# A change to a kernel

A Trainium2 kernel in Tile. Each change is traced through the code before it is run; then its result is given, and at the end why.

## The inputs

From the reference program:

~~~python
D_MODEL = 1024
BATCH = 1
SEQ = 256
DEPTH = 2
GRID_W = 64
CTX_LEN = 256
MLA_HEADS = 8
Q_LORA = 256
KV_LORA = 128
NOPE_DIM = 64
ROPE_DIM = 32
V_DIM = 64
ROPE_THETA = 10000.0
Q_BLOCK = 128
SSD_HEADS = 8
SSD_HEAD_DIM = 64
SSD_INNER = SSD_HEADS * SSD_HEAD_DIM
SSD_GROUPS = 2
SSD_STATE = 64
CONV_W = 5
CHUNK = 128
MLA_COLS = Q_LORA + KV_LORA + ROPE_DIM
XBC_DIM = SSD_INNER + 2 * SSD_GROUPS * SSD_STATE
SSD_COLS = SSD_INNER + XBC_DIM + 2 * SSD_HEADS
IN_COLS = MLA_COLS + SSD_COLS
MIX_WIDTH = MLA_HEADS * V_DIM + SSD_INNER
N_GROUPS = 4
EXPERTS_PER_GROUP = 8
N_EXPERTS = N_GROUPS * EXPERTS_PER_GROUP
TOP_K_INNER = 2
EXPERT_FF = 256
EPS = 1e-6
kernel_name = "hybrid_mla_ssd_hmoe_prefix_dit"
~~~

The reference program's inputs, by name, type and shape:

~~~text
x: float32 [1, 256, 1024]
c: float32 [1, 1024]
ctx: float32 [1, 256, 1024]
c_ctx: float32 [1024]
w_mod: float32 [2, 1024, 6144]
b_mod: float32 [2, 6144]
norm1_g: float32 [2, 1024]
norm2_g: float32 [2, 1024]
w_in: float32 [2, 1024, 1712]
q_norm_g: float32 [2, 256]
w_qb: float32 [2, 256, 768]
kv_norm_g: float32 [2, 128]
w_kvb: float32 [2, 128, 1024]
conv_w: float32 [2, 5, 768]
conv_b: float32 [2, 768]
a_log: float32 [2, 2, 8]
dt_bias: float32 [2, 2, 8]
d_skip: float32 [2, 8]
ssd_norm_g: float32 [2, 512]
w_out: float32 [2, 1024, 1024]
router_w1: float32 [2, 1024, 4]
router_b1: float32 [2, 4]
router_w2: float32 [2, 1024, 32]
router_b2: float32 [2, 32]
w_gate: float32 [2, 32, 1024, 256]
w_up: float32 [2, 32, 1024, 256]
w_down: float32 [2, 32, 256, 1024]
final_g: float32 [1024]
~~~

## The kernel

This version passes the check below. Parts that the changes do not touch are left out, as marked.

~~~python
import concourse.bass as bass
import concourse.tile as tile
from concourse import mybir
F32 = mybir.dt.float32
F32R = mybir.dt.float32r
I32 = mybir.dt.int32
AF = mybir.ActivationFunctionType
ALU = mybir.AluOpType
AX = mybir.AxisListType
PSUM = bass.MemoryType.PSUM
DRAM = bass.MemoryType.DRAM
D = 1024
EPS = 1e-6
ATT_SCALE = 96.0 ** -0.5
NE = 32
CAPS = (64, 32)
RING = 1
WHB = 4
BIG_BUFS = 10
LOOK = 3
BIG = 1.0e30
LOAD_TAGS = ("RBBBBBBBBWWWWBB", "RBBBBBBWWWWBBBB")
RAW = ("RRRBRRR", "RBBRRRR")
H2M = "AVAV"
H2A = "GGGGVVVV"
LTG = ("GV", "GV")
WG = ("GV", "GV")
MG = ("GV", "GV")
XKEY = ("gu", 0, 0)
AHEAD = ((1, "B", 1, 0), (3, "B", 2, 0), (3, "B", 3, 0))
SMALL = ({2: 'ccxx', 3: 'pppq', 4: 'yyqj', 8: 'mmMM'}, {4: 'pppq', 7: 'yyqj', 6: 'MMlk', 10: 'saom', 12: 'ccxx', 16: 'XYUZ'})
EARLY = 5
QUARTER = {"c": ("cv", 2), "x": ("xw", 2), "p": ("p", 3), "t": ("pT", 2), "y": ("yt", 2), "j": ("jk", 1), "q": ("xp", 2),
           "b": ("bm", 2), "m": ("sml", 2), "M": ("M", 4), "h": ("hx", 1)}
MTAGS = ("pppt", "tyyx")
MSMALL = 5
MBULK = (1, 0, 1, 0, 1, 0, 1, 0, 1, 0, 0, 0, 0, 0)
WOB = ("WWWW", "WWWW")
FB = (99, 5)
BMK = 6
LATE = ((15, 16, 17), (16,))
PINM = (False, True)
AH = (3, 2)
LK = (0, 1, 3, 6)
WK = 5
GB = 0
OE = "VVVVGGGG"
PIN0 = True
HB = "GV"
TK = (-1, -1, -1, -1, 0, 1, 2, 3)
EADD = ("GGGGGGGG", "GGGG")
SPOS = (13, 12)
ET = mybir.EngineType
TAIL_ENG = {ET.PE, ET.DVE, ET.Activation, ET.Pool}
FIN_ENG = {ET.PE, ET.DVE, ET.Activation, ET.Pool}
ME = {ET.PE}
MODS = (((0, 1), (0, 2), (1, 0)), ((1, 1), (1, 2)))
ATT_W = (70.0, 45.0)
SSD_W = (28.0, 15.0)
MOD_W = (28.0, 18.0)
CPK = {}
_o = 0
for _n, _w in (("n1g", 16), ("qg", 4), ("kvg", 2), ("ssg", 8), ("cw", 60), ("cb", 12), ("bsh", 16), ("bsc", 16)):
    CPK[_n] = (_o, _w)
    _o += _w
CPK_W = _o
KC = {}
_o = 0
for _n, _w in (("ident", 128), ("sel", 2), ("iota", 128), ("rope", 512), ("ropc", 2),
               ("tok", 4), ("le", 128), ("ge", 128), ("kcos", 64), ("ksin", 64)):
    KC[_n] = (_o, _w)
    _o += _w
KC_W = _o
KC_A = KC["kcos"][0]
RPK_W = 152
def _tile_kernel(tc, A, out, dbg=None):
    nc = tc.nc
    pin = tc.keep_in_program_order
    V, S, G, T = nc.vector, nc.scalar, nc.gpsimd, nc.tensor
    from contextlib import ExitStack, nullcontext
    es = ExitStack()
    cp = es.enter_context(tc.tile_pool(name="const", bufs=1))
    P = es.enter_context(tc.tile_pool(name="main", bufs=1))
    psB = es.enter_context(tc.tile_pool(name="psB", bufs=2, space=PSUM))
    psC = es.enter_context(tc.tile_pool(name="psC", bufs=2, space=PSUM))
    psY = es.enter_context(tc.tile_pool(name="psY", bufs=1, space=PSUM))
    psT = es.enter_context(tc.tile_pool(name="psT", bufs=2, space=PSUM))
    psM = es.enter_context(tc.tile_pool(name="psM", bufs=1, space=PSUM))
    dp = es.enter_context(tc.tile_pool(name="dram", bufs=1, space=DRAM))
    def bk():
        return psB.tile([128, 512], F32, tag="bk", name="bk")
    def sc():
        return psC.tile([128, 512], F32, tag="sc", name="sc")
    def py_():
        return psY.tile([128, 512], F32, tag="py", name="py")
    def tp():
        return psT.tile([128, 512], F32, tag="tp", name="tp")
    def md_():
        return psM.tile([128, 512], F32, tag="md", name="md")
    def big(name, dt=F32):
        return P.tile([128, 2048], dt, tag="big", name=name, bufs=BIG_BUFS)
    def wh(name, dt=F32):
        return P.tile([128, 2048], dt, tag="wh", name=name, bufs=WHB)
    def ringt():
        return P.tile([128, 2048], F32, tag="ring", name="ring", bufs=RING)
    def tw(tag, bufs, name, dt=F32):
        return P.tile([128, 512], dt, tag=tag, name=name, bufs=bufs)
    def t4(name):
        return P.tile([128, D], F32, tag="t4", name=name, bufs=2)
    def sm(shape, tag, bufs=1, dt=F32):
        return P.tile(shape, dt, tag=tag, name=tag, bufs=bufs)
    pinned = [False]
    def rload(src, shape, t=None, after=None):
        n = 1
        for s in shape[1:]:
            n *= s
        v = (wh("wl") if t is None else t)[:, :n]
        if after is not None:
            V.tensor_copy(v[:, 0:1], after)
        d = nc.sync.dma_start(v, src)
        if pinned[0]:
            pin(d)
        if len(shape) == 3:
            v = v.rearrange("p (a b) -> p a b", a=shape[1])
        return v
    def dump(name, ap):
        if dbg is not None and name in dbg:
            nc.gpsimd.dma_start(dbg[name], ap)
    xs = cp.tile([128, 4, D], F32, name="xs")
    kc = cp.tile([128, KC_A + 256], F32, name="kc")
    kd = cp.tile([128, KC_W - KC_A + CPK_W + RPK_W + 128], F32, name="kd")
# ... lines 132 to 135 left out
    ke = cp.tile([128, 544], F32, name="ke")
    rw, ones, rM = ke[:, 0:288].rearrange("p (k e) -> p k e", k=8), ke[:, 288:416], ke[:, 416:544].rearrange("p (t e) -> p t e", t=4)
    cc = cp.tile([128, 8, 2], F32, name="cc")
    csT = kc[:, KC_A:KC_A + 256].rearrange("p (k m) -> p k m", k=8)
    mhalf = cp.tile([128, 8], F32, name="mhalf")
    rev = cp.tile([128, 32], F32, name="rev")
    revb = cp.tile([128, 4], F32, name="revb")
# ... lines 143 to 145 left out
    for t in range(4):
        nc.sync.dma_start(xs[:, t], A["xin"][t])
    V.memset(csT, 0.0)
    V.memset(mhalf, -0.5)
    V.memset(ones, 1.0)
    for g in range(4):
        G.memset(revb[:, g:g + 1], (4 - g) * BIG)
    def kcs(n):
        o, w = KC[n]
        return kd[:, o - KC_A:o - KC_A + w] if o >= KC_A else kc[:, o:o + w]
    def cps(n, l):
        o, w = CPK[n]
        return cpk[:, o + l * (w // 2):o + (l + 1) * (w // 2)]
    ident, le, ge, iota = kcs("ident"), kcs("le"), kcs("ge"), kcs("iota")
    rope = kcs("rope").rearrange("p (a t) -> p a t", a=2)
    ropc = kcs("ropc")
    rws = {}
    kcos = kcs("kcos").rearrange("p (a t) -> p a t", a=2)
    ksin = kcs("ksin").rearrange("p (a t) -> p a t", a=2)
    S.activation(csT[:, :, 0:2], cc, AF.Silu)
    def late_consts(after):
        V.tensor_copy(kc[:, 130:131], after)
        V.tensor_copy(rpk[:, 0, 0:1], after)
        rws[0] = rw
        V.tensor_copy(kd[:, 0:1], after)
        V.tensor_copy(rws[0][:, 0, 0:1], after)
        nc.sync.dma_start(kc[:, 130:KC_A], A["kc"][:, 130:KC_A])
        nc.sync.dma_start(kd[:, 0:kd_c], A["kc"][:, KC_A:])
        nc.sync.dma_start(rpk.rearrange("p l c -> p (l c)"), A["rpk"].to_broadcast([128, 152]))
        nc.sync.dma_start(rws[0], A["rw"][0])
    def rstd_of(ss, n, dim, r=None):
        if r is None:
            r = P.tile([128, 8], F32, tag="rstd", name="rstd", bufs=4)[:, :n]
        G.tensor_scalar(r, ss, 1.0 / dim, EPS, op0=ALU.mult, op1=ALU.add)
        G.tensor_tensor(r, r, mhalf[:, :n], op=ALU.pow)
        return r
    modd = {}
    modT = {}
    def mod_norm1(l, pre=()):
        a1 = cp.tile([128, 2, 8], F32, tag="a1", name="a1", bufs=2)
        b1 = cp.tile([128, 2, 8], F32, tag="b1", name="b1", bufs=2)
        modT[l, "a1"], modT[l, "b1"] = a1, b1
        for b in range(8):
            w = pre[b] if b < len(pre) else rload(A["wm0"][l, b], [128, 8, 256], big("wm") if pre else None)
            pm = md_()
            for k in range(8):
                g = k % 4
                T.matmul(pm[32 * g:32 * g + 32, 0:256], csT[:, k, :], w[:, k], start=(k < 4), stop=(k >= 4))
            mr = tw("bm", 2, "mr")[:, 0:256]
            V.tensor_copy(mr, pm[:, 0:256])
            yield 0.9
            pt = tp()
            for s in range(2):
                T.matmul(pt[:, 2 * s:2 * s + 2], mr[:, s * 128:(s + 1) * 128], kcs("sel"), start=True, stop=True)
            V.tensor_scalar(b1[:, :, b], pt[:, 0:2], cps("bsh", l)[:, b:b + 1], None, op0=ALU.add)
            V.tensor_scalar(a1[:, :, b], pt[:, 2:4], cps("bsc", l)[:, b:b + 1], 1.0, op0=ALU.add, op1=ALU.add)
            V.tensor_scalar(a1[:, :, b], a1[:, :, b], cps("n1g", l)[:, b:b + 1], None, op0=ALU.mult)
            yield 0.1
    def qload(src, tags, after=None):
        q = []
        for n, a in enumerate(tags):
            if a == "o":
                t = kcs("rope")
            elif a == "k":
                t = kd[:, 0:512]
            elif a == "w":
                t = ke[:, 0:512]
            elif a == "l":
                t = kc[:, KC["le"][0]:KC["le"][0] + 512]
            elif a in "XYUZ":
                t = xs[:, a in "XY", (a in "YZ") * 512:(a in "YZ") * 512 + 512]
            elif a == "s":
                t2 = sm([128, D], "sact")
                t = t2[:, 0:512]
            elif a == "a":
                t = t2[:, 512:1024]
            else:
                tag, bufs = QUARTER[a]
                t = P.tile([128, 520], F32, tag=tag, name="we", bufs=bufs)[:, 0:512] if a == "q" else tw(tag, bufs, "we")
            if after is not None:
                G.tensor_copy(t[:, 0:1], after)
            nc.sync.dma_start(t, src[:, n * 512:(n + 1) * 512])
            q.append(t)
        return q
    nmod = [0]
    ahead = {}
    def load_ahead(l, point):
        for p, tag, e, h in AHEAD if l else ():
            if p == point:
                v = rload(A["wgu"][1, e, h], [128, 4, 512], {"R": ringt, "B": lambda: big("we"), "W": lambda: wh("we")}[tag]())
                ahead["gu", e, h] = [v[:, n] for n in range(4)]
    def mod_group(l, i, pre=()):
# ... lines 238 to 240 left out
        pm = md_()
        q = {}
        def chunk(k, ahead=False):
            if k not in q and k < 8:
                src = A["wmod"][l, i - 1, k]
                if k < len(pre):
                    q[k] = [pre[k][:, g * 512:(g + 1) * 512] for g in range(4)]
                elif l and nmod[0] < MSMALL:
                    q[k] = qload(src, MTAGS[k % 2])
                    nmod[0] += 1
                elif not ahead:
                    w = rload(src, [128, 2048])
                    q[k] = [w[:, g * 512:(g + 1) * 512] for g in range(4)]
            return q.get(k)
        for k in range(8):
# ... lines 256 to 265 left out
            w = chunk(k)
            chunk(k + 1, True)
            for g in range(4):
                T.matmul(pm[32 * g:32 * g + 32, :], csT[:, k, :], w[g],
                         start=(k == 0), stop=(k == 7))
            yield 0.94
        mr = bm
        V.tensor_tensor(mr, pm, bm, op=ALU.add)
        if i == 2:
            V.scalar_tensor_tensor(mr[0:64], mr[0:64], 1.0, n2[0:64], op0=ALU.add, op1=ALU.mult)
        dt_ = dp.tile([128, 512], F32, tag=f"modd{l}{i}", name=f"modd{l}{i}")
# ... lines 277 to 284 left out
        d = cp.tile([128, 2, 8], F32, tag=nm, name=nm)
        modT[l, nm] = d
# ... lines 287 to 289 left out
    def mod_bcast(l, name, who, dst):
        i, sec = {"g1": (1, 0), "sh2": (1, 1), "a2": (2, 0), "g2": (2, 1)}[name]
        a = 64 * sec + who
        nc.gpsimd.dma_start(dst.rearrange("p (a b) -> p a b", a=2),
                            modd[l, i][a:a + 33:32, :].unsqueeze(0).to_broadcast([128, 2, 512]))
        return dst
    h2d = {}
    fin = {}
    def weave(*streams):
        live = [[g, 0.0, w] for g, w in streams]
        while live:
            cur = min(live, key=lambda e: e[1] / e[2])
            try:
                cur[1] += next(cur[0])
            except StopIteration:
                live.remove(cur)
    def drain(g):
        for _ in g:
            pass
    def take(g, n):
        for _ in range(n):
            next(g, None)
    def chain(*gens):
        for g in gens:
            yield from g
    def heads(ap):
        return ap.rearrange("p (h d) -> p h d", h=8)
    def hb(ap8):
        return ap8.unsqueeze(2).to_broadcast([128, 8, 64])
    def mixer(l):
# ... lines 320 to 330 left out
        def loads(n, after=None):
            while len(wraw) < min(n, 7):
                i = len(wraw)
                wraw.append(rload(wsrc[i], [128, wlen[i]], big("wr") if RAW[l][i] == "B" else ringt(), after))
        def split(hi, lo, src, eng=V):
            S.activation(hi, src, AF.Copy)
            eng.tensor_tensor(lo, src, hi.bitcast(F32), op=ALU.subtract)
        def split_next(engs=(V, V)):
            n = len(wspl)
            w = wlen[n] // 2
            h_, l_ = wh("wh", F32R), wh("wl", F32R)
            for c in range(2):
                p = slice(c * w, (c + 1) * w)
                split(h_[:, p], l_[:, p], wraw[n][:, p], engs[c])
            wspl.append((h_[:, 0:2 * w], l_[:, 0:2 * w]))
        def weights(i):
            loads(i + 2)
            while len(wspl) < min(i + 2 - (i == 0), 7):
                split_next()
                loads(len(wspl) + 1)
            return wspl[i]
        def mm3(o, a, b, start, stop):
            T.matmul(o, a[0], b[0], start=start, stop=False)
            T.matmul(o, a[0], b[1], start=False, stop=False)
            T.matmul(o, a[1], b[0], start=False, stop=stop)
# ... lines 356 to 377 left out
        def lows():
            hLt = [big("hL", F32R).rearrange("p (k t) -> p k t", k=4) for _ in range(2)]
            hL.extend(hLt[k // 4][:, k % 4] for k in range(8))
        def transp(k, keep=None):
            pt = tp() if keep is None else keep
            for t in range(4):
                T.transpose(pt[:, t * 128:(t + 1) * 128], xn[t][:, k * 128:(k + 1) * 128], ident)
            if keep is not None:
                return pt
            if l == 0:
                S.activation(hT[k], pt, AF.Copy)
            else:
                modulate(k, pt)
        def modulate(k, src):
            a1, b1 = modT[l, "a1"], modT[l, "b1"]
            h = hT[k] if l == 0 else tw("M", 4, "hf")
            S.activation(h[:, 0:256], src[:, 0:256], AF.Identity, bias=b1[:, 1, k:k + 1], scale=a1[:, 1, k:k + 1])
            V.tensor_scalar(h[:, 256:512], src[:, 256:512], a1[:, 0, k:k + 1], b1[:, 0, k:k + 1],
                            op0=ALU.mult, op1=ALU.add)
            dump(f"hT{l}_{k}", h)
            split(hH[k], hL[k], h)
# ... lines 399 to 407 left out
            def more(n):
                while len(pre) < min(n, 8):
                    pre.append(rload(A["wm0"][0, len(pre)], [128, 8, 256], big("wm")))
# ... lines 411 to 422 left out
        else:
# ... lines 424 to 430 left out
            def turn(k, t):
                if t == 0:
                    pk[k] = tp()
                T.transpose(pk[k][:, t * 128:(t + 1) * 128], xn[t][:, k * 128:(k + 1) * 128], ident)
            def scale(t, eng, h=None):
                c = slice(0, D) if h is None else slice(h * 512, (h + 1) * 512)
                if eng is V:
                    V.tensor_scalar(xn[t][:, c], xs[:, t, c], rx[:, t], None, op0=ALU.mult)
                else:
                    S.activation(xn[t][:, c], xs[:, t, c], AF.Copy, scale=rx[:, t])
# ... lines 441 to 491 left out
        def hs_(k, sl):
            return hH[k][:, sl], hL[k][:, sl]
# ... lines 494 to 512 left out
        def g_xbc(order):
            w = None
            for blk in order:
# ... lines 516 to 524 left out
                xp = P.tile([128, 520], F32, tag="xp", name="xp", bufs=2).rearrange("p (a t) -> p a t", a=2)
# ... lines 526 to 555 left out
        def g_z():
            z_ = big("zt") if ctx_out else kvqa[:, 1024:2048]
            zts.append(z_.rearrange("p (t c) -> p t c", t=len(qtiles)))
            for s in range(2):
                w = [w.rearrange("p (k c) -> p k c", k=8) for w in weights(5 + s)]
                for t in qtiles:
                    pm = bk()
                    for k in range(8):
                        mm3(pm[:, 0:256], hs_(k, slice(t * 128, (t + 1) * 128)), [v[:, k] for v in w], k == 0, k == 7)
                    S.activation(zts[0][:, t - qtiles[0], s * 256:(s + 1) * 256], pm[:, 0:256], AF.Silu)
                    yield 2.6
# ... lines 567 to 607 left out
        sact = sm([128, D], "sact")
        spt, act = sact[:, 0:512], sact[:, 512:1024]
        def cut(src, o, n, pat=None, **kw):
            v = src[:, o:o + n]
            return v if pat is None else v.rearrange(pat, **kw)
# ... lines 613 to 653 left out
        def g_k():
            kTt = big("kT").rearrange("p (i e t) -> p i e t", i=2, e=2)
            kTs.extend(kTt[:, i] for i in range(2))
            vts.append(big("vt").rearrange("p (t c) -> p t c", t=4))
            for i in range(2):
                S.activation(kTs[i][64:128, 0, :], krT[64:128], AF.Copy)
                V.tensor_copy(kTs[i][0:64, 1, :], krT[0:64])
            yield 0.0
        def g_v():
            for t in range(4):
                pm = bk()
                T.matmul(pm, kvaT[:, t * 128:(t + 1) * 128], wkv[:, 512:1024], start=True, stop=True)
                S.activation(vts[0][:, t], pm, AF.Copy)
                yield 0.86
        oTs = []
        def otile(i, t):
            p = t // 2 if l == 0 else 0
            while len(oTs) <= p:
                oTs.append(big("oT"))
            return oTs[p].rearrange("p (k t) -> p k t", k=8)[:, 4 * i:4 * i + 4, (t % 2) * 128:(t % 2 + 1) * 128]
# ... lines 674 to 689 left out
        def scores(kq, t, e):
            kT, qT = kq
            nk = 256 if t < 2 else 512
            pm = sc()
            T.matmul(pm[:, 0:nk], qT[:, e, t * 128:(t + 1) * 128], kT[:, e, 0:nk], start=True, stop=True)
            mx = sm([128, 4], "mx", 4)
            V.reduce_max(mx[:, 1:2], pm[:, 0:nk], axis=AX.X, negate=True)
            p = tw("p", 3, "p")
            S.activation(p[:, 0:nk], pm[:, 0:nk], AF.Exp, bias=mx[:, 1:2], accum_out=mx[:, 2:3])
            V.reciprocal(mx[:, 3:4], mx[:, 2:3])
            V.tensor_scalar(p[:, 0:nk], p[:, 0:nk], mx[:, 3:4], None, op0=ALU.mult)
            return p
        def flip(t, p):
            nk = 256 if t < 2 else 512
            pt = tp()
            for k in range(nk // 128):
                T.transpose(pt[:, k * 128:(k + 1) * 128], p[:, k * 128:(k + 1) * 128], ident)
            pT = tw("pT", 2, "pT")
            S.activation(pT[:, 0:nk], pt[:, 0:nk], AF.Copy)
            return pT
        def attend(a, t, e, pT, py):
            h = 2 * a + e
            nk = 256 if t < 2 else 512
            for k in range(nk // 128):
                T.matmul(py[e * 64:(e + 1) * 64, 0:128], vts[0][:, k, h * 64:(h + 1) * 64], pT[:, k * 128:(k + 1) * 128],
                         start=(k == 0), stop=(k == nk // 128 - 1))
# ... lines 716 to 751 left out
        def g_dt():
# ... lines 753 to 780 left out
            ad = dp.tile([4, 16, 128], F32, tag=f"ad{l}", name=f"ad{l}")
# ... lines 782 to 820 left out
        def g_ssd():
# ... lines 822 to 824 left out
            for t in qtiles:
# ... lines 826 to 845 left out
                    (G if LTG[l][g] == "G" else V).tensor_tensor(Lt, fb[:, 4 * g:4 * g + 4],
                                    acs[:, 0, t, 4 * g:4 * g + 4].unsqueeze(2).to_broadcast([128, 4, 128]), op=ALU.subtract)
# ... lines 848 to 859 left out
                    (G if MG[l][g] == "G" else V).tensor_tensor(w_, w_, Lt, op=ALU.mult)
                    Ms[g] = w_
                    yield 0.1
                for d in range(2):
                    if (d, t) not in hprev:
                        continue
                    hp = hprev[d, t]
                    pi = bk()
                    for g in range(2):
                        T.matmul(pi[:, g * 256:(g + 1) * 256], cB[:, g, tk], hp, start=True, stop=True)
                    yi = P.tile([128, 520], F32, tag="xp", name="yi", bufs=2)[:, 0:512]
                    V.tensor_tensor(heads(yi), heads(pi), hb(eac[:, 0, t, 8 * d:8 * d + 8]), op=ALU.mult)
                    G.tensor_tensor(yt, yt, yi, op=ALU.add)
                    yield 0.86
                py = bk()
                for h in range(8):
                    T.matmul(py[:, h * 64:(h + 1) * 64], Ms[h // 4][:, h % 4], xt[:, t, h * 64:(h + 1) * 64], start=True, stop=True)
                V.tensor_tensor(yt, yt, py, op=ALU.add)
                V.tensor_tensor(yt, yt, zt[:, t - qtiles[0]], op=ALU.mult)
# ... lines 879 to 881 left out
                ry = rstd_of(sy, 1, 512)
                S.activation(yt, yt, AF.Copy, scale=ry)
                yield 1.75
                yield 0.01
# ... lines 886 to 888 left out
                for b in range(4):
                    V.tensor_scalar(otile(1, t)[:, b], pt[:, b * 128:(b + 1) * 128], cps("ssg", l)[:, b:b + 1], None, op0=ALU.mult)
                yield 0.44
        bulk = chain(g_xbc((4, 5, 0, 1, 2, 3)), g_z())
        take(bulk, 2)
        load_ahead(l, 2)
        drain(g_prep())
        load_ahead(l, 1)
        for n, _ in enumerate(bulk):
            if l:
                take(mods, MBULK[n])
        load_ahead(l, 0)
        wkv = rload(A["wkvb"][l], [128, 1024])
        wq = rload(A["wqb"][l], [128, 2, 1024])
        drain(g_k())
        drain(g_v())
        load_ahead(l, 3)
        weave((g_att(), ATT_W[l]), (g_ssd(), SSD_W[l]), (mods, MOD_W[l]))
        return [o.rearrange("p (k t) -> p k t", k=8) for o in oTs]
    def route_out(l, oT):
        qt = [0, 1, 2, 3] if l == 0 else [2, 3]
        nT = len(qt)
        tq = slice(qt[0], 4)
        cap = CAPS[l]
        per = 128 // cap
        whos = (1, 0) if l == 0 else (0,)
        q0 = qt[0] * 128
        nq = nT * 128
        if l == 0:
            h2d[l] = dp.tile([nT * 128, D], F32, tag=f"h2d{l}", name=f"h2d{l}")
        pairs = ((0, 1), (2, 3)) if l == 0 else ((2, 3),)
        wo = {}
        for hf in range(2):
            for b in range(2):
                wo[b, hf] = rload(A["wout"][l, b, hf], [128, 4, 512], big("wo") if WOB[l][2 * hf + b] == "B" else wh("wo"))
        R = {}
        R["lg"] = sm([128, 4, 36], "lg")
        R["m1"] = sm([128, 4, 1], "m1")
        R["v8"] = sm([128, 4, 8], "v8")
        R["k8"] = sm([128, 4, 8], "k8")
        R["key"] = sm([128, 4, 32], "key")
        R["M"] = rM
        R["pk"] = sm([128, 4, 2], "pk")
        R["sA"] = sm([128, 32], "sA")
        R["rv"] = tw("hx", 1, "rv").rearrange("p (t k c e) -> p t k c e", t=4, k=2, c=2)
        if l:
            R["sid"] = sm([128, 2, 2, 8], "sid")
            boff = sm([128, 8], "boff")
            V.tensor_scalar(boff, iota[:, 0:8], -128.0, 32.0 * cap, op0=ALU.mult, op1=ALU.add)
        ca, cz = tw("bm", 2, "ca"), tw("bm", 2, "cz")
        lm = ca[:, 0:128].rearrange("p (t e) -> p t e", t=4)
        tt = ca[:, 128:256].rearrange("p (t e) -> p t e", t=4)
        t4_ = ca[:, 256:272].rearrange("p (t e) -> p t e", t=4)
        cbs = cz[:, 0:144].rearrange("p (t e) -> p t e", t=4)
# ... lines 943 to 945 left out
        for who in whos:
            rwp[who] = tw("sml", 2, "rwp")[:, 0:288].rearrange("p (k e) -> p k e", k=8)
            V.tensor_tensor(rwp[who], rws[l], modT[l, "a2"][:, who].unsqueeze(2).to_broadcast([128, 8, 36]), op=ALU.mult)
            pr = md_()
            for k in range(8):
                T.matmul(pr[:, 0:36], modT[l, "sh2"][:, who, k:k + 1].to_broadcast([128, 128]), rws[l][:, k],
                         start=(k == 0), stop=(k == 7))
            V.tensor_tensor(cbs[:, 2 - 2 * who:4 - 2 * who] if who == 0 else cbs[:, 0:2],
                            pr[:, 0:36].unsqueeze(1).to_broadcast([128, 2, 36]),
                            rpk[:, l, 40:76].unsqueeze(1).to_broadcast([128, 2, 36]), op=ALU.add)
        g1t = sm([128, D], "sact") if l == 0 else big("g1")[:, 0:D]
        g1 = {}
        def g1_load(who):
            g1[who] = mod_bcast(l, "g1", who, g1t)
        g1_load(whos[0])
        ab = {}
        abt = big("ab") if l == 0 else None
        def ab_load(who):
            t_ = abt
            ab[who] = (mod_bcast(l, "a2", who, t_[:, 0:1024]), mod_bcast(l, "sh2", who, t_[:, 1024:2048]))
# ... lines 966 to 974 left out
        def halves(src, n, th, nh, tl, nl, eng):
            hi = (P.tile([128, 520], F32R, tag=th, name="hi", bufs=nh))[:, 0:n] if th == "xp" else tw(th, nh, "hi", F32R)[:, 0:n]
            lo = (P.tile([128, 520], F32R, tag=tl, name="lo", bufs=nl))[:, 0:n] if tl == "xp" else tw(tl, nl, "lo", F32R)[:, 0:n]
            S.activation(hi, src, AF.Copy)
            eng.tensor_tensor(lo, src, hi.bitcast(F32), op=ALU.subtract)
            return hi, lo
        def mul(t, b, po, tag=("yt", 2)):
            xm[t, b] = tw(*tag, "tmp")
            V.tensor_tensor(xm[t, b], po, g1[1 if t < 2 else 0][:, b * 512:(b + 1) * 512], op=ALU.mult)
        def add(t, b, eng):
            x_ = xs[:, t, b * 512:(b + 1) * 512]
            eng.tensor_tensor(x_, x_, xm.pop((t, b)), op=ALU.add)
        def sqr(t, b):
            S.activation(tw("jk", 1, "junk"), xs[:, t, b * 512:(b + 1) * 512], AF.Square, accum_out=ss2[:, t, b:b + 1])
        def mean(t, b, other):
            G.tensor_scalar((r2 if other else sq)[:, t], ss2[:, t, b:b + 1], 1.0 / D, sq[:, t] if other else EPS,
                            op0=ALU.mult, op1=ALU.add)
        def root(t):
            G.tensor_tensor(r2[:, t], r2[:, t], mhalf[:, 0:1], op=ALU.pow)
        def turn(t, b):
            pt = tp()
            for k in range(4):
                T.transpose(pt[:, k * 128:(k + 1) * 128], xs[:, t, (4 * b + k) * 128:(4 * b + k + 1) * 128], ident)
            pts[t, b] = pt
        def keep(t, b, eng):
            x_ = tw("M", 4, "xT").rearrange("p (k t) -> p k t", k=4)
            src = pts.pop((t, b)).rearrange("p (k t) -> p k t", k=4)
            if eng is V:
                V.tensor_copy(x_, src)
            else:
                S.activation(x_, src, AF.Copy)
            xTs[t, b] = x_
        def rmat(t, b):
            for k in range(4 * b, 4 * b + 4):
                T.matmul(prv[t], xTs[t, b][:, k % 4], rwp[1 if t < 2 else 0][:, k], start=(k == 0), stop=(k == 7))
# ... lines 1010 to 1014 left out
        def onehot(t):
            j = t - qt[0]
            for k in range(2):
                if (j % 2, k) == (0, 0):
                    oht.append(tw("bm" if l else "pT", 2, "oh"))
                o_ = (j % 2) * 256 + k * 128
                oh[t, k] = oht[-1][:, o_:o_ + 128].rearrange("p (a b) -> p a b", a=per)
                V.tensor_scalar(oh[t, k], iota[:, 0:cap].unsqueeze(1).to_broadcast([128, per, cap]), pkf[:, t, k:k + 1], None, op0=ALU.is_equal)
        def tokens(t):
            j = t - qt[0]
            for k in range(2):
                V.tensor_scalar(R["rv"][:, t, k, 0], keyf[:, t], k8[:, t, k:k + 1], kcs("tok")[:, j:j + 1],
                                op0=ALU.is_equal, op1=ALU.mult)
        def pick(pair):
            s2 = slice(pair[0], pair[0] + 2)
            for t in pair:
                V.scalar_tensor_tensor(lgf[:, t], prv[t], r2[:, t], cbs[:, t], op0=ALU.mult, op1=ALU.add)
            if pair[0] != qt[0]:
                before(pair)
            V.reduce_max(m1f[:, s2], lgf[:, s2, 0:4], axis=AX.X)
            for t in pair:
                V.scalar_tensor_tensor(t4_[:, t], lgf[:, t, 0:4], m1f[:, t], revb, op0=ALU.is_equal, op1=ALU.mult)
            V.reduce_max(gr[:, s2, 0:1], t4_[:, s2], axis=AX.X)
            for t in pair:
                V.scalar_tensor_tensor(lm[:, t].rearrange("p (g e) -> p g e", g=4), t4_[:, t].unsqueeze(2).to_broadcast([128, 4, 8]),
                                       gr[:, t, 0:1], lgf[:, t, 4:36].rearrange("p (g e) -> p g e", g=4),
                                       op0=ALU.subtract, op1=ALU.add)
            for t in pair:
                V.max(v8[:, t], lm[:, t])
            for t in pair:
                V.scalar_tensor_tensor(tt[:, t], lm[:, t], v8[:, t, 1:2], rev, op0=ALU.is_ge, op1=ALU.mult)
            for t in pair:
                V.scalar_tensor_tensor(keyf[:, t], lm[:, t], v8[:, t, 0:1], tt[:, t], op0=ALU.is_ge, op1=ALU.add)
            for t in pair:
                V.max(k8[:, t], keyf[:, t])
            for t in pair:
                V.tensor_scalar(Mf[:, t], keyf[:, t], k8[:, t, 1:2], None, op0=ALU.is_ge)
        def before(pair):
            j = pair[0] - qt[0]
            for i in range(j):
                T.matmul(pos[:, 32 * j:32 * j + 64], ones, Mf[:, i:i + 1].to_broadcast([128, 2, 32]), start=(i == 0), stop=False)
        def place(pair):
            s2 = slice(pair[0], pair[0] + 2)
            M, pk = Mf[:, s2], pkf[:, s2]
            j = pair[0] - qt[0]
            pp = pos[:, 32 * j:32 * j + 64]
            T.matmul(pp, lt, M, start=(j == 0), stop=False)
            T.matmul(pp[:, 32:64], ones, M[:, 0], start=False, stop=True)
            for t in pair:
                for k in range(2):
                    V.scalar_tensor_tensor(tk2[:, t, k], keyf[:, t], k8[:, t, k:k + 1], pp[:, 32 * (t - pair[0]):32 * (t - pair[0]) + 32],
                                           op0=ALU.is_equal, op1=ALU.mult)
            V.reduce_sum(pk, tk2[:, s2], axis=AX.X)
            if l:
                sd = sm([128, 2, 2], "sd")
                ob = sm([128, 2, 2], "ob")
                er = sm([128, 2, 2], "er")
                V.scalar_tensor_tensor(er, k8[:, s2, 0:2], 1.0, k8[:, s2, 0:2], op0=ALU.is_ge, op1=ALU.subtract)
                V.scalar_tensor_tensor(sd, er, 64.0 * cap, pk, op0=ALU.mult, op1=ALU.add)
                V.tensor_scalar(ob, pk, float(cap), 1.0e6, op0=ALU.is_ge, op1=ALU.mult)
                V.tensor_tensor(sd, sd, ob, op=ALU.add)
                for i in range(2):
                    V.tensor_tensor(R["sid"][:, i], sd[:, i].unsqueeze(2).to_broadcast([128, 2, 8]),
                                    boff.unsqueeze(1).to_broadcast([128, 2, 8]), op=ALU.add)
                return
            for t in pair:
                onehot(t)
            spread(pair)
        def spread(pair):
            j = pair[0] - qt[0]
            for t in pair:
                for k in range(2):
                    T.matmul(slt[:, 32 * (j // 2):32 * (j // 2) + 32], oh[t, k].rearrange("p a b -> p (a b)"), R["rv"][:, t, k, 0],
                             start=(t % 2 == 0 and k == 0), stop=(t % 2 == 1 and k == 1))
            if j == 0:
                V.tensor_copy(R["sA"], slt[:, 0:32])
        def h2a(t, b, eng):
            c = slice(b * 512, (b + 1) * 512)
            a2b = ab[1 if t < 2 else 0][0]
            if b == 0:
                hres[t] = t4("h2")
                dump(f"x1_{l}_{t}", xs[:, t])
            h2 = hres[t]
            if eng is V:
                V.scalar_tensor_tensor(h2[:, c], xs[:, t, c], r2[:, t], a2b[:, c], op0=ALU.mult, op1=ALU.mult)
            else:
                S.activation(h2[:, c], xs[:, t, c], AF.Copy, scale=r2[:, t])
        def h2p(t, b):
            c = slice(b * 512, (b + 1) * 512)
            if b == 0:
                hres[t] = t4("h2")
            G.tensor_tensor(hres[t][:, c], xs[:, t, c], ab[1 if t < 2 else 0][0][:, c], op=ALU.mult)
        def h2s(t, b):
            h2 = hres[t][:, b * 512:(b + 1) * 512]
            S.activation(h2, h2, AF.Copy, scale=r2[:, t])
        def h2m(t, b):
            c = slice(b * 512, (b + 1) * 512)
            G.tensor_tensor(hres[t][:, c], hres[t][:, c], ab[1 if t < 2 else 0][0][:, c], op=ALU.mult)
        def h2b(t, b, eng):
            c = slice(b * 512, (b + 1) * 512)
            eng.tensor_tensor(hres[t][:, c], hres[t][:, c], ab[1 if t < 2 else 0][1][:, c], op=ALU.add)
        def h2w(t):
            (nc.sync if t < 2 else nc.scalar).dma_start(h2d[l][t * 128:(t + 1) * 128, :], hres[t])
            dump(f"h2_{l}_{t}", hres[t])
        def emit_h2(pair):
            for t in pair:
                m = S if H2M[t] == "A" else V
                for b in range(2):
                    h2a(t, b, m)
                    if m is S:
                        h2m(t, b)
                    h2b(t, b, V if H2A[2 * t + b] == "V" else G)
                h2w(t)
        prev = None
        for pair in pairs:
            last = pair[0] == 2
            banks = {}
            def prod(k, t, b, ops):
                o2, w2 = ops
                if k == 0:
                    banks[b, t] = sc() if b else bk()
                tk = slice((t - pair[0]) * 128, (t - pair[0] + 1) * 128)
                for n, (x, y) in enumerate(((0, 0), (0, 1), (1, 0))):
                    T.matmul(banks[b, t], o2[x][:, tk], w2[b][y], start=(k == 0 and n == 0), stop=(k == 7 and n == 2))
            held = None
            for k in range(8):
                o2 = halves(oT[pair[0] // 2 - qt[0] // 2][:, k], 256, "cv", 2, "xp", 2, G if prev and OE[k] == "G" else V)
                if last and k == 7:
                    lo = P.tile([128, D], F32R, tag="t4", name="lo", bufs=2)
                    w2 = []
                    for b in range(2):
                        hi = tw("M", 4, "hi", F32R)
                        S.activation(hi, wo[b, 1][:, 3], AF.Copy)
                        V.tensor_tensor(lo[:, b * 512:(b + 1) * 512], wo[b, 1][:, 3], hi.bitcast(F32), op=ALU.subtract)
                        w2.append((hi, lo[:, b * 512:(b + 1) * 512]))
# ... lines 1150 to 1188 left out
        with tc.manual_schedule(engines=TAIL_ENG):
# ... lines 1190 to 1218 left out
            root(3)
            keep(2, 1, V)
            rmat(2, 1)
            sqr(2, 1)
            mean(2, 1, 1)
            root(2)
            if l == 0:
                h2p(2, 1)
            keep(3, 1, V)
            rmat(3, 1)
            if l == 0:
                h2s(2, 0)
                h2s(2, 1)
                h2a(3, 0, V)
                h2b(3, 0, G)
                h2a(3, 1, V)
                h2b(3, 1, G)
                h2w(3)
            pick(prev)
            if l == 0:
                h2b(2, 0, G if HB[0] == "G" else V)
                h2b(2, 1, G if HB[1] == "G" else V)
                h2w(2)
                for t in prev:
                    tokens(t)
            place(prev)
        gt4 = sm([128, 2, 4, 1], "gt")
        R["gt4"] = gt4
        e4 = sm([128, 4, 4], "e4")
        pt_ = sm([128, 4, 1], "pt_")
        dv = sm([128, 4, 1], "dv")
        gt = gt4[:, :, tq]
        def gates():
            V.tensor_tensor(e4[:, tq], lgf[:, tq, 0:4], m1f[:, tq].to_broadcast([128, nT, 4]), op=ALU.subtract)
            V.tensor_tensor(dv[:, tq], v8[:, tq, 1:2], v8[:, tq, 0:1], op=ALU.subtract)
            S.activation(e4[:, tq], e4[:, tq], AF.Exp)
            S.activation(gt[:, 1], dv[:, tq], AF.Exp)
            V.reduce_sum(pt_[:, tq], e4[:, tq], axis=AX.X)
            V.tensor_scalar(dv[:, tq], gt[:, 1], 1.0, None, op0=ALU.add)
            V.tensor_tensor(pt_[:, tq], pt_[:, tq], dv[:, tq], op=ALU.mult)
            V.reciprocal(gt[:, 0], pt_[:, tq])
            V.tensor_tensor(gt[:, 1], gt[:, 1], gt[:, 0], op=ALU.mult)
        R["gates"] = gates
        if l:
            for t in (2, 3):
                hres[t] = t4("h2")
                dump(f"x1_{l}_{t}", xs[:, t])
                S.activation(hres[t], xs[:, t], AF.Copy, scale=r2[:, t])
        R.update(pos=pos, slt=slt, oh=oh, hres=hres, cap=cap, per=per, nT=nT, qt=qt, onehot=onehot, tokens=tokens)
        return R
    def moe(l, R):
# ... lines 1270 to 1274 left out
        def add_gu(b, part):
            ex = list(range(b * per, (b + 1) * per))
            seq.extend(("gu", e, part) for e in ex)
        def add_dn(b):
            hs = (0, 1) if lastl and b == nb - 1 else (2,)
            seq.extend(("dn", e, h) for h in hs for e in range(b * per, (b + 1) * per))
# ... lines 1281 to 1295 left out
        def load(i, after=None):
# ... lines 1297 to 1299 left out
            if key[0] == "dn" and key[2] < 2:
                w = loaded.get(("dn", key[1], 2))
                if w is None:
                    w = {"B": big, "W": wh, "R": lambda n: ringt()}[LOAD_TAGS[l][nslot[0] % len(LOAD_TAGS[l])]]("we")
                    nslot[0] += 1
                    w = w.rearrange("p (k c) -> p k c", k=2)
# ... lines 1306 to 1318 left out
        def ensure(n):
            while ptr[0] < min(n, len(seq)):
                if seq[ptr[0]] not in seen:
                    load(ptr[0])
                ptr[0] += 1
        def get(*key):
            if key not in loaded:
                ensure(seq.index(key) + 1)
            return loaded.pop(key)
        slt, pos, oh = R["slt"], R["pos"], R["oh"]
        cmi = sm([128, 1], "cmi", 1, I32)
        def count():
            pc = pos[:, 128:160]
            for i, t in enumerate(qt):
                T.matmul(pc, ones, R["M"][:, t], start=(i == 0), stop=(i == nT - 1))
            cmx = sm([128, 1], "cmx")
            V.reduce_max(cmx, pc, axis=AX.X)
            V.tensor_copy(cmi, cmx)
# ... lines 1337 to 1340 left out
        for i in SMALL[l]:
            if i not in LATE[l]:
                load(i)
        pinned[0] = False
        ensure(len(SMALL[l]) + len(LOAD_TAGS[l]))
        rv, gt4, k8, key = R["rv"], R["gt4"], R["k8"], R["key"]
        tid = sm([128, 4, 16], "tid")
# ... lines 1348 to 1350 left out
        if l == 0:
            idx = sm([128, 16], "idx", 1, I32)
            for e in range(per):
                rows = slice(e * cap, (e + 1) * cap)
                V.tensor_tensor(idx[rows, 0:nb], sv[rows, 1, :, e], R["sA"][rows].rearrange("p (b e) -> p b e", e=per)[:, :, e], op=ALU.add)
        def gather(b):
            if l:
# ... lines 1358 to 1362 left out
                    V.scalar_tensor_tensor(q, iota, R["sid"][:, j, 1, b:b + 1], q, op0=ALU.is_equal, op1=ALU.add)
                    xgs[b].append(q)
                return
            xgs[b] = sm([128, D], "sact") if b % 3 == 2 else t4("xg")
            G.indirect_dma_start(out=xgs[b], out_offset=None, in_=h2d[l][:],
                                 in_offset=bass.IndirectOffsetOnAxis(ap=idx[:, b:b + 1], axis=0),
                                 bounds_check=nT * 128 - 1, oob_is_err=False)
        if l:
            ptb = tw("sml", 2, "PT")
        gate = None
        for b in range(AH[l]):
            gather(b)
            if l == 0 and b == GB:
                gate = sm([128, 1], "gate")
                pin(G.tensor_copy(gate, iota[:, 0:1]))
        if l == 0:
            count()
            R["gates"]()
            S.activation(sm([128, 1], "warm"), mhalf[:, 0:1], AF.Silu)
            fallback(l, R, gt4, cmi)
            for i in LATE[l]:
                load(i, gate)
        def slots():
            if l:
                R["gates"]()
                for t in qt:
                    R["onehot"](t)
                    R["tokens"](t)
            for t in qt:
                for k in range(2):
                    V.tensor_scalar(rv[:, t, k, 1], key[:, t], k8[:, t, k:k + 1], gt4[:, k, t], op0=ALU.is_equal, op1=ALU.mult)
            n = 0
            for t in qt:
                for k in range(2):
                    T.matmul(slt[:, 32 if l else 64:96], oh[t, k].rearrange("p a b -> p (a b)"),
                             rv[:, t, k, 0 if l else 1:2].rearrange("p c e -> p (c e)"), start=(n == 0), stop=(n == 2 * nT - 1))
                    n += 1
            for e in range(per):
                rows = slice(e * cap, (e + 1) * cap)
                V.tensor_copy(gs[rows, 0:nb], sv[rows, 2, :, e])
                if l:
                    V.tensor_copy(tid[rows, 0, 0:nb], sv[rows, 1, :, e])
                else:
                    V.tensor_tensor(tid[rows, 0, 0:nb], sv[rows, 1, :, e], R["sA"][rows].rearrange("p (b e) -> p b e", e=per)[:, :, e], op=ALU.add)
        if l:
            S.activation(sm([128, 1], "warm"), mhalf[:, 0:1], AF.Silu)
        g2 = {}
        def gate2():
            if l == 0:
                g2t = big("g2")
                for who in (1, 0):
                    g2_ = mod_bcast(l, "g2", who, g2t[:, who * 1024:(who + 1) * 1024])
                    g2[who] = [g2_[:, 0:512], g2_[:, 512:1024]]
                return
            g2[0] = []
            for h in range(2):
                g2[0].append(tw("bm", 2, "g2"))
                nc.gpsimd.dma_start(g2[0][h], modd[l, 2][64 + 32 * h:65 + 32 * h, :].to_broadcast([128, 512]))
# ... lines 1421 to 1425 left out
        def step(n=1):
            for _ in range(n):
                next(comb[0], None)
        def stage_b(b):
            xg = xgs.pop(b)
            h_ = []
            a2, b2 = (modT[l, "a2"], modT[l, "sh2"]) if l else (None, None)
            for kk in range(2):
                pt = tp()
# ... lines 1435 to 1456 left out
        def stage_c(b, part):
            if part == 0:
                pgs[b] = bk()
            pg = pgs[b]
            ex = list(range(b * per, (b + 1) * per))
            w = [get("gu", e, part) for e in ex]
            for k in range(4):
                for i in range(per):
                    c = slice(i * cap, (i + 1) * cap)
                    T.matmul(pg[c], xgT[b][part][:, k, c], w[i][k], start=(part == 0 and k == 0), stop=(part == 1 and k == 3))
        def stage_d1(b):
            pg = pgs.pop(b)
            sa = P.tile([128, 520], F32, tag="xp", name="sa", bufs=2)[:, 0:512] if l else tw("pT", 2, "sa")
            S.activation(sa[:, 0:256], pg[:, 0:256], AF.Silu)
            V.tensor_tensor(sa[:, 0:256], sa[:, 0:256], pg[:, 256:512], op=ALU.mult)
            sgs[b] = sa
        def stage_d2(b):
            sa = sgs[b]
            pt = tp()
            for k in range(2):
                T.transpose(pt[:, k * 128:(k + 1) * 128], sa[:, k * 128:(k + 1) * 128], ident)
            V.tensor_copy(sa[:, 256:512], pt[:, 0:256])
# ... lines 1479 to 1499 left out
        def stage_p(b):
            Pm[b] = tw("p", 3, "P", F32R)
            for j in range(nT):
                V.tensor_scalar(Pm[b][:, j * 128:(j + 1) * 128], iota, tid[:, j, b:b + 1], None, op0=ALU.is_equal)
        def stage_y(b, hs=(0, 1)):
            pd = pds[b]
            ys = []
            for h in hs:
                yh = tw("cv", 2, "yh", F32R)
                yl = tw("xw", 2, "yl", F32R)
                S.activation(yh, pd[h], AF.Copy, scale=gs[:, b:b + 1])
                V.scalar_tensor_tensor(yl, pd[h], gs[:, b:b + 1], yh.bitcast(F32), op0=ALU.mult, op1=ALU.subtract)
                ys.append((yh, yl))
            yss[b] = ys
        def stage_e(b, hs=(0, 1), eng=None, alt=False):
            ys = yss.pop(b)
            pm = Pm[b]
# ... lines 1517 to 1528 left out
        def sqr(t, h, src):
            S.activation(tw("jk", 1, "junk"), src, AF.Square, accum_out=ssx[:, t, h:h + 1])
            G.tensor_scalar(rx[:, t], ssx[:, t, h:h + 1], 1.0 / D, rx[:, t] if h else EPS, op0=ALU.mult, op1=ALU.add)
            if h:
                G.tensor_tensor(rx[:, t], rx[:, t], mhalf[:, 0:1], op=ALU.pow)
        def fold(b, who):
            y = tw("bm", 2, "yf")
            V.scalar_tensor_tensor(y, pds[b][1], gs[:, b:b + 1], g2[who][1], op0=ALU.mult, op1=ALU.mult)
            return y
# ... lines 1538 to 1582 left out
            def heads_():
                stage_y(b, (0,))
                for who in (1, 0):
                    y[who] = fold(b, who)
            def low(t):
                ys = yss[b][0]
                po = py_() if t % 2 else tp()
                T.matmul(po, Pm[b][:, t * 128:(t + 1) * 128], ys[0], start=True, stop=False)
                T.matmul(po, Pm[b][:, t * 128:(t + 1) * 128], ys[1], start=False, stop=True)
                tm[t] = tw(*(("yt", 2) if t % 2 else ("xw", 2)), "tmp")
                V.tensor_tensor(tm[t], po, g2[1 if t < 2 else 0][0], op=ALU.mult)
            def high(t):
                pc[t] = bk()
                T.matmul(pc[t], pm[:, t * 128:(t + 1) * 128], y[1 if t < 2 else 0], start=True, stop=True)
            def add(t, h):
                x_ = xs[:, t, h * 512:(h + 1) * 512]
                (V if h or t == 3 else G).tensor_tensor(x_, x_, pc[t] if h else tm[t], op=ALU.add)
                S.activation(tw("jk", 1, "junk"), x_, AF.Square, accum_out=ssx[:, t, h:h + 1])
            def mean(t, h):
                end = h != (t == 3)
                G.tensor_scalar(rx[:, t], ssx[:, t, h:h + 1], 1.0 / D, rx[:, t] if end else EPS, op0=ALU.mult, op1=ALU.add)
                if end:
                    G.tensor_tensor(rx[:, t], rx[:, t], mhalf[:, 0:1], op=ALU.pow)
# ... lines 1606 to 1639 left out
    def fallback(l, R, gt4, cmi):
# ... lines 1641 to 1644 left out
        with tc.If(cnt > cap):
            fb = [] if l else [big("fb"), big("fb")]
            def part(n, tag, bufs):
                return tw(tag, bufs, "f" + tag) if l else fb[n // 4][:, (n % 4) * 512:(n % 4 + 1) * 512]
            rv = part(0, "hx", 1).rearrange("p (t k c e) -> p t k c e", t=4, k=2, c=2)
# ... lines 1650 to 1709 left out
    for l in range(2):
        oT = mixer(l)
        R = route_out(l, oT)
        moe(l, R)
    es.close()
def _arrays(inputs):
# ... lines 1716 to 1720 left out
    a["cc"] = c_(np.stack([f["c"][0], f["c_ctx"]], -1).reshape(8, 128, 2).transpose(1, 0, 2))
    a["wm0"] = c_(f["w_mod"][:, :, 0:2048].reshape(2, 8, 128, 2, 8, 128).transpose(0, 4, 2, 1, 3, 5).reshape(2, 8, 128, 2048))
    a["wmod"] = c_(f["w_mod"][:, :, 2048:].reshape(2, 8, 128, 2, 2048).transpose(0, 3, 1, 2, 4))
    a["bmod"] = c_(f["b_mod"].reshape(2, 3, 4, 512))
# ... lines 1725 to 1753 left out
    kcn["ident"] = np.eye(128, dtype=f32)
    kcn["sel"] = (i[:, None] % 32 == np.arange(2)[None, :]).astype(f32)
    kcn["le"] = (i[:, None] <= i[None, :]).astype(f32)
    kcn["ge"] = (i[:, None] >= i[None, :]).astype(f32)
    kcn["iota"] = np.tile(np.arange(128, dtype=f32), (128, 1))
    inv = f32(10000.0) ** (-np.arange(8, dtype=f32) / f32(8))
    row, cl = np.repeat(np.arange(4), 64), np.tile(np.arange(64), 4)
# ... lines 1761 to 1767 left out
    rt *= f32(ATT_SCALE)
    kcn["rope"] = rt[:, :, 256:].reshape(128, 512)
    kcn["ropc"] = rt[:, :, 0]
    kcn["kcos"] = np.concatenate([cos, cos], 1).reshape(2, 128, 32).transpose(1, 0, 2).reshape(128, 64)
    kcn["ksin"] = np.concatenate([-sin, sin], 1).reshape(2, 128, 32).transpose(1, 0, 2).reshape(128, 64)
    kcn["tok"] = (np.arange(4)[None, :] * 128 + i[:, None]).astype(f32)
    a["kc"] = c_(np.concatenate([kcn[n] for n in KC], 1).astype(f32))
    return a
def _build(nc, arrays, dbg_shapes=None):
    A = {k: nc.dram_tensor(k, v.shape, mybir.dt.from_np(v.dtype), kind="ExternalInput").ap() for k, v in arrays.items()}
    out = nc.dram_tensor("out", (256, D), F32, kind="ExternalOutput").ap()
    dbg = {k: nc.dram_tensor("dbg_" + k, s, F32, kind="ExternalOutput").ap() for k, s in (dbg_shapes or {}).items()}
    with tile.TileContext(nc) as tc:
        _tile_kernel(tc, A, out, dbg)
def kernel(**inputs):
    import concourse.bacc as bacc
    from concourse.bass_utils import run_bass_kernel_spmd
    arrays = _arrays(inputs)
    nc = bacc.Bacc("TRN2", target_bir_lowering=False, num_devices=1)
    _build(nc, arrays)
    r = run_bass_kernel_spmd(nc, [arrays], core_ids=[0])
    return r.results[0]["out"].reshape(1, 256, D)
~~~

## The check

Each version is built for the chip and then run in the instruction-level simulator with its race detector on. The run must end, and the outputs must be finite and agree with the reference within bounds. A version can fail by a data race, a semaphore race, a deadlock, NaN or inf, wrong values, a read of memory that it has not written, or a refusal by the build. The simulator fills memory that was never written with NaN and refuses most reads of bytes that still belong to an earlier tile. Tile gives a tile its slot at its first write; tiles of one tag take their slots in the order in which the code first writes them, while other ready work may be reordered; a deadlock over slots is found when the kernel is built. The race detector takes semaphore waits and drains, with what follows from them, as order. Queue order serves between TensorE's matmuls and transposes, except in the row-tile case below; on another engine it does not order a compute instruction's write after an earlier compute instruction's read, whatever the distance. It also counts as data races, when nothing orders them, two engines on one PSUM bank and 32-partition quadrant, reads included; two matmuls from different row tiles of one tiling mode into one bank and quadrant; and two Pool instructions in which different Q7 cores both read or both write the same 16 partitions, the cores being counted from each operand's start partition. A wait on an engine's compute instruction covers its earlier compute instructions. Most reads of SBUF or PSUM bytes last written under another tensor's name are refused, padding included.

## Change 1, to the kernel above

~~~diff
--- before.py
+++ after.py
@@ -19,7 +19,7 @@
 BIG_BUFS = 10
 LOOK = 3
 BIG = 1.0e30
-LOAD_TAGS = ("RBBBBBBBBWWWWBB", "RBBBBBBWWWWBBBB")
+LOAD_TAGS = ("RBBBBWWWWBBBBBB", "RBBBBBBWWWWBBBB")
 RAW = ("RRRBRRR", "RBBRRRR")
 H2M = "AVAV"
 H2A = "GGGGVVVV"
@@ -54,7 +54,7 @@
 TAIL_ENG = {ET.PE, ET.DVE, ET.Activation, ET.Pool}
 FIN_ENG = {ET.PE, ET.DVE, ET.Activation, ET.Pool}
 ME = {ET.PE}
-MODS = (((0, 1), (0, 2), (1, 0)), ((1, 1), (1, 2)))
+MODS = (((0, 1), (0, 2)), ((1, 1), (1, 2)))
 ATT_W = (70.0, 45.0)
 SSD_W = (28.0, 15.0)
 MOD_W = (28.0, 18.0)
@@ -201,6 +201,40 @@
             V.tensor_scalar(a1[:, :, b], pt[:, 2:4], cps("bsc", l)[:, b:b + 1], 1.0, op0=ALU.add, op1=ALU.add)
             V.tensor_scalar(a1[:, :, b], a1[:, :, b], cps("n1g", l)[:, b:b + 1], None, op0=ALU.mult)
             yield 0.1
+    def mod_next(l):
+        a1 = cp.tile([128, 2, 8], F32, tag="a1", name="a1", bufs=2)
+        b1 = cp.tile([128, 2, 8], F32, tag="b1", name="b1", bufs=2)
+        modT[l, "a1"], modT[l, "b1"] = a1, b1
+        off = sm([128, 8], "off")
+        G.tensor_scalar(off, cps("bsc", l), 1.0, None, op0=ALU.add)
+        G.tensor_tensor(off, off, cps("n1g", l), op=ALU.mult)
+        tiles = [big("wm") for _ in range(4)]
+        def fetch(b):
+            nc.sync.dma_start(tiles[b % 4], A["wm0"][l, b])
+        for b in range(4):
+            fetch(b)
+        yield
+        def rows(b):
+            w = tiles[b % 4].rearrange("p (k c) -> p k c", k=8)
+            pm = bk()
+            for k in range(8):
+                g = k % 4
+                T.matmul(pm[32 * g:32 * g + 32, 0:256], csT[:, k, :], w[:, k], start=(k < 4), stop=(k >= 4))
+            if b < 4:
+                fetch(b + 4)
+            mr = P.tile([128, 520], F32, tag="xp", name="mr", bufs=2)[:, 0:256]
+            S.activation(mr, pm[:, 0:256], AF.Copy)
+            return pm, mr
+        cur = rows(0)
+        for b in range(8):
+            pm, mr = cur
+            if b < 7:
+                cur = rows(b + 1)
+            for s in range(2):
+                T.matmul(pm[:, 256 + 2 * s:258 + 2 * s], mr[:, s * 128:(s + 1) * 128], kcs("sel"), start=True, stop=True)
+            S.activation(b1[:, :, b], pm[:, 256:258], AF.Identity, bias=cps("bsh", l)[:, b:b + 1])
+            S.activation(a1[:, :, b], pm[:, 258:260], AF.Identity, bias=off[:, b:b + 1], scale=cps("n1g", l)[:, b:b + 1])
+            yield
     def qload(src, tags, after=None):
         q = []
         for n, a in enumerate(tags):
@@ -921,7 +955,9 @@
         for hf in range(2):
             for b in range(2):
                 wo[b, hf] = rload(A["wout"][l, b, hf], [128, 4, 512], big("wo") if WOB[l][2 * hf + b] == "B" else wh("wo"))
-        R = {}
+        nxt = mod_next(1) if l == 0 else iter(())
+        take(nxt, 1)
+        R = {"next": nxt}
         R["lg"] = sm([128, 4, 36], "lg")
         R["m1"] = sm([128, 4, 1], "m1")
         R["v8"] = sm([128, 4, 8], "v8")
@@ -1077,6 +1113,8 @@
                     V.tensor_tensor(R["sid"][:, i], sd[:, i].unsqueeze(2).to_broadcast([128, 2, 8]),
                                     boff.unsqueeze(1).to_broadcast([128, 2, 8]), op=ALU.add)
                 return
+            if pair[0] == 2:
+                take(nxt, 1)
             for t in pair:
                 onehot(t)
             spread(pair)
@@ -1234,6 +1272,7 @@
                 h2a(3, 1, V)
                 h2b(3, 1, G)
                 h2w(3)
+            take(nxt, 3)
             pick(prev)
             if l == 0:
                 h2b(2, 0, G if HB[0] == "G" else V)
@@ -1378,6 +1417,7 @@
         if l == 0:
             count()
             R["gates"]()
+            drain(R["next"])
             S.activation(sm([128, 1], "warm"), mhalf[:, 0:1], AF.Silu)
             fallback(l, R, gt4, cmi)
             for i in LATE[l]:
~~~

### Trace

1. The hunks, in order.
- `LOAD_TAGS[0]`: the four "W" move from positions 9–12 to 5–8; the count stays R 1, B 10, W 4. Tags `ring` (1), `big` (10), `wh` (4).
- `MODS[0]` loses `(1, 0)`: layer 1's `mod_norm1` leaves the layer-0 weave, with its `md`, `tp`, `bm` and `wh` tiles.
- New `mod_next`: `a1`/`b1` (2 slots each), new tag `off` [128, 8], four `big` tiles, eight `bk` tiles, eight `xp` tiles named `mr`.
- `route_out`: `take(nxt, 1)` after the `wo` loads; `R["next"]`.
- `place`: `take(nxt, 1)` for pair (2, 3), layer 0 only.
- Tail: `take(nxt, 3)` before `pick(prev)`.
- `moe`: `drain(R["next"])` after `gates`, before `fallback`.

2. Generator walk, layer 0. The first take runs to the bare `yield`: `off`, fetches 0–3. `take(nxt, 3)` runs `rows(0)`, then b = 0 (`rows(1)`, sel 0), b = 1 (`rows(2)`, sel 1), b = 2 (`rows(3)`, sel 2). The take in `place` runs b = 3 (`rows(4)`, sel 3). The drain runs b = 4..7: `rows(5..7)`, sel 4–7. All eight columns of `a1` and `b1` are written before `mixer(1)` reads `modT[1, "a1"]`. For l = 1 `iter(())` makes every take empty.

3. Values. Old: `a1 = (pt + bsc + 1) * n1g`. New: `pm * n1g + off` with `off = (bsc + 1) * n1g`; an ACTIVATE computes `func(scale * in + bias)`, so they agree to rounding. `bsc` and `n1g` have widths 16, halved per layer to 8, matching `off`. Columns 256:258 are s = 0 (old `pt[:, 0:2]`, shift) and 258:260 are s = 1. `fetch` loads [128, 2048] and the view k = 8 gives 256 columns per k, as `wm0` is laid out.

4. Refill of `tiles[b % 4]`. `fetch(b + 4)` is traced after the eight matmuls of `rows(b)` that read the tile and before `rows(b + 4)` reads it; Tile tracks that write-after-read and read-after-write on one tile. Closed by the position of `if b < 4: fetch(b + 4)`.

5. PSUM bits in `pm`. k = 0..3 start in quadrants 0..3, k = 4..7 accumulate in the same quadrants; the Trainium skill, PSUM — Partial Sum Buffer, gives the zero region as bank × written quadrants, so the four groups are independent. Do the sel matmuls with `start=True` damage columns 0:256? They clear bits, not data, and they read `mr`, which exists only after `S.activation(mr, pm[:, 0:256], AF.Copy)`. That dependency also orders the ScalarE read before the PE write into the bank. The later reads of 256:260 follow the sel matmuls. All matmuls here have K = 128 from partition 0: one row tile.

6. Engines. GpSimd touches only SBUF (`off`, `cpk`), 128 partitions from 0, each core on its own 16. ScalarE reads PSUM and writes fp32 SBUF, with [128, 1] fp32 scale and bias. `Copy` and `Identity` are filler functions. All legal.

7. `bk` slots (2). In the last pair `banks[0, 2]` and `banks[0, 3]` hold both. `pm0` and `pm1` are needed together, since `rows(1)` is traced before sel 0. The readers of those banks, `mul(t, 0, …)`, feed `xs`, which `turn`, `sqr` and `root(2)`, `root(3)` consume before `take(nxt, 3)`; both banks are free by then. Inside `tc.manual_schedule` the PE order is rows0, rows1, sel0, rows2: `pm2` needs `pm0`'s slot, released by the two Identity reads of b = 0, traced before `rows(2)`. No cycle. After b = 2, `pm3` stays live across `pick`; after b = 3, `pm4` stays live until the drain. Whether `pos`, `slt`, `prv` are `bk` tiles is in lines left out (943–945, 966–974, 1010–1014).

8. `xp` slots (2). In the pair loop `halves(…, "xp", 2, …)` lows are read by `prod`, finished before `take(nxt, 3)`. `mr(b+2)` needs `mr(b)`'s slot, released by sel b, traced earlier. At l = 0 `stage_d1` uses `pT`, so the held `mr4` meets no other `xp` user before the drain.

9. `big` slots in `route_out(0)`. Live: two `oT`, four `wm`, `ab`: 7 of 10 (`WOB` puts `wo` in `wh`). The `wm` fetches wait for mixer tiles to be released and `ab` is first written after them; the mixer's `kT`, `vt`, `zt` are dead once attention and SSD end. Enough room.

10. `big` slots in `moe(0)`. `ensure(len(SMALL[0]) + len(LOAD_TAGS[0]))` traces 19 loads, 15 of them tagged, in order R, B×4, W×4, B×6, before the gathers and the drain. Held against them: four `wm` tiles, whose last readers `rows(5..7)` are traced in the drain (`tiles[0]` ends with `rows(4)` in `place`). `oT` is released by the last pair's splits and `ab` by tail work, so 10 − 3 = 7 slots come free without the drain: B1–B7. B8–B10 wait for `rows(5)`, `rows(6)`, `rows(7)`. Can those run first? They need fetches 5–7, traced in `rows(1..3)`, ahead of the `ensure` loads on the sync queue, plus `bk` and `xp` slots released by sel 4.., none of which reads an expert weight. A waiting load on SP can hold back later SP work. `count` and `gates` use PE, DVE and ACT; the gathers are on GpSimd; `h2w` is traced earlier. The drain therefore proceeds and frees the three slots.

11. `fallback` takes two `big("fb")` inside `tc.If`, a block scheduled as a unit. With ten B loads live and their consumers `stage_c` after the block, no slot would be left. The same count holds in the passing version: its string also has ten B. So some of the 19 entries are not loaded before the block: `LATE[0] = (15, 16, 17)` are loaded after `fallback`, and `ensure` skips keys in `seen`. Lines that fill `seen` and count `nslot` are left out, so the exact number is not formed. What the printed lines do give: the four `wm` tiles are fully read before `fallback`, so at the `If` they hold nothing. The reorder can only change how many B precede a cut; moving W earlier lowers or keeps that number for any prefix (first nine: old R+8B, new R+4B+4W).

12. `wh` slots. The W loads now come earlier; they need the four `wo` slots, released by the last pair's splits, all traced before `moe`. Release order for later reuse depends on `seq`, left out; W tiles are now consumed earlier in `seq`, not later.

13. Removed block: `mod_norm1(1)` took its own tiles and waits with it. `a1` slot 2 is first written later, while slot 1 keeps layer 0's tile. `off` adds 32 bytes per partition.

14. Weighing. Values, PSUM bits and operand legality close at steps 3, 5 and 6. The riskiest new access is the PE write to `pm[:, 256:260]` in the bank ScalarE has just read, closed by its input `mr`. The remaining exposure is a slot cycle on `big` or `bk`, partly in unseen lines, then SBUF space; no printed line forms a cycle. A pass is forecast, a deadlock being the next most likely result.

Verdict before the run: it passes the check (chance of passing: 66 in 100).

### Result

The version deadlocked.

~~~text
DeadlockException: Deadlock detected!
Tile ring_3853 (needed by I-3854, InstDMACopy from kernel.py::120) is waiting for a slot of tag 'ring' (without tag= or offset=, a tile's tag is its name) of pool 'main' (bufs=1); all of that tag's slots are held by ring_3041.
Tile bk_3162 (needed by I-3163, InstMatmult from kernel.py::222) is waiting for a slot of tag 'bk' (without tag= or offset=, a tile's tag is its name) of pool 'psB' (bufs=2); all of that tag's slots are held by bk_3132, bk_3147.
Tile xg_3591 (needed by I-3594, InstDMACopy from kernel.py::1406) is waiting for a slot of tag 't4' of pool 'main' (bufs=2); all of that tag's slots are held by xg_3102, xg_3108.
Tile sact_3769 (needed by I-3772, InstDMACopy from kernel.py::1406) is waiting for a slot of tag 'sact' (without tag= or offset=, a tile's tag is its name) of pool 'main' (bufs=1); all of that tag's slots are held by sact_3112.
Tile mr_3141 (needed by I-3142, InstActivation from kernel.py::226) is waiting for a slot of tag 'xp' of pool 'main' (bufs=2); all of that tag's slots are held by we_3073, we_3079.
Tile we_3976 (needed by I-3977, InstDMACopy from kernel.py::120) is waiting for a slot of tag 'wh' of pool 'main' (bufs=4); all of that tag's slots are held by we_3051, we_3053, we_3055, we_3057.
If the tiles on a line above must be live at the same time, raise bufs= for their tag or give some of them another tag.
  line 1827, in kernel: _build(nc, arrays)
  line 1820, in _build: with tile.TileContext(nc) as tc:
~~~

## Trying a fix

The message has mr_3141 waiting for an `xp` slot, both held by we_3073 and we_3079. In `qload` the letter "q" takes tag `xp`; `SMALL[0]` has 'pppq' and 'yyqj', so the `load(i)` loop takes both slots for expert weights. It is traced before `drain(R["next"])`; `stage_c` or later code reads them after it. The drain's first `rows` call, `rows(5)`, writes its `mr` to `xp`: the new tag choice in `mod_next` sets the fault off. bk_3132 and bk_3147 are `pm` of `rows(5)` and `rows(6)`, and bk_3162 is that of `rows(7)`; it follows from the stuck `mr`, as the loads and gathers likely do. The repair needs a tag with room beside the small loads. `pT` holds the one-hots and `bm` holds `cbs` through `pick`; `M` has four slots, and 'mmMM' takes two.

~~~diff
--- before.py
+++ after.py
@@ -223,5 +223,5 @@
             if b < 4:
                 fetch(b + 4)
-            mr = P.tile([128, 520], F32, tag="xp", name="mr", bufs=2)[:, 0:256]
+            mr = tw("M", 4, "mr")[:, 0:256]
             S.activation(mr, pm[:, 0:256], AF.Copy)
             return pm, mr
~~~

The `xT` tiles of tag `M` are last read by `rmat`, traced before `take(nxt, 3)`, so the early `mr` tiles find slots. Beside the two small `M` loads, two slots remain for the alternating `mr` tiles, and sel 4 needs no later `mr`. The tag keeps its size, so no SBUF is added. Left-out users of `M`, and `big` or `wh` slots once the drain and `fallback` run, are the remaining risks; a pass is more likely than not. Chance of passing: 77 in 100.

The patched version passed the check.

The run confirms that `xp` was the blocking tag and that four `M` slots serve both the `xT` tiles and `mr`; the patched version was not run on a chip. The patch cures the fault and keeps the whole change. It gives up some freedom: the first `mr` tiles may wait for the readers of the `xT` tiles, and the two small "M" loads for the readers of the first `mr` tiles. A tag of its own for `mr`, at the same line, would avoid that if SBUF has room for it.

## Why change 1 failed

The rule given with the check decides the case: tiles of one tag are first written in the order of the code, so an `mr` traced behind the two "q" tiles cannot pass them, and the slot that sel 4 frees goes to the second of them. Their readers cannot run first: `stage_c` takes its `pg` from `bk`, behind the `bk` tiles of `rows(5)` to `rows(7)`, and the `pm` of `rows(5)` is held until its `mr` can be written. Before the change, `mod_norm1` took `mr` from `bm` inside the mixer, before these loads were traced.

On a chip. The build stops while the instructions are being ordered, so no program exists and nothing reaches a chip.

The trace in hindsight. Step 8 went wrong: "At l = 0 `stage_d1` uses `pT`, so the held `mr4` meets no other `xp` user before the drain." It named only uses where "xp" is written at the call and did not resolve the letters of `SMALL` through `QUARTER`. The `QUARTER` entry, the two "q" letters and the load loop above the drain were all printed; the part of `load` that would call `qload` was not, but the message names the two tiles.

Step 10 inherited the error: "`bk` and `xp` slots released by sel 4.., none of which reads an expert weight" and "The drain therefore proceeds" overlook that the slot freed by sel 4 goes to an expert weight. Its 19 is a bound on the index into `seq`, not a count of loads. Step 14 named `big` and `bk` as the exposure and left `xp` closed; its "no printed line forms a cycle" is false.

To carry over. When a change moves a generator's short-lived tiles to a later point and borrows an existing tag, list every tile of that tag traced between the first and last take, including those named through lookup tables such as `QUARTER`. If they fill the slots and their readers must wait for the drained work, here through the order of the `bk` tiles, the slots cycle.
